# A change to a kernel

A Trainium2 kernel in raw Bass. Each change is traced through the code before it is run; then its result is given, and at the end why.

## The inputs

From the reference program:

~~~python
D_MODEL = 1024
BATCH = 1
SEQ = 256
DEPTH = 2
GRID_W = 64
CTX_LEN = 256
HEAD_DIM = 64
MIX_HEADS = D_MODEL // HEAD_DIM
A_Q_HEADS = MIX_HEADS // 2
A_KV_HEADS = A_Q_HEADS // 4
B_Q_HEADS = MIX_HEADS - A_Q_HEADS
B_KV_HEADS = B_Q_HEADS // 4
WINDOW = 128
BLOCK = 128
NA_ROWS = 8
NA_COLS = 16
NA_QCOLS = 16
NA_KCOLS = NA_QCOLS + NA_COLS
C_HEADS = D_MODEL // (2 * HEAD_DIM)
C_V_DIM = 2 * HEAD_DIM
D_FF = 4 * D_MODEL
ROPE_THETA = 10000.0
EPS = 1e-6
A_QW = A_Q_HEADS * HEAD_DIM
A_KVW = A_KV_HEADS * HEAD_DIM
B_QW = B_Q_HEADS * HEAD_DIM
B_KVW = B_KV_HEADS * HEAD_DIM
EVEN_WIDTHS = (A_QW, A_KVW, A_KVW, B_QW, B_KVW, B_KVW)
EVEN_IN = A_QW + 2 * A_KVW + B_QW + 2 * B_KVW
EVEN_OUT = A_QW + B_QW
C_QKW = C_HEADS * 2 * HEAD_DIM
C_VW = C_HEADS * C_V_DIM
ODD_IN = 2 * C_QKW + C_VW
A_HEADS = 6
A_NOPE = 64
A_ROPE = 32
A_V = 64
Q_LORA = 768
KV_LORA = 256
B_HEADS = 6
DILATED_PATTERNS = ((128, 1), (512, 4), (2048, 16))
C_HEADS_2 = 4
IDX_HEADS = 8
IDX_DIM = 64
def setup_inputs(seed=0):
    out = dict(first_inputs(seed))
    for name, value in second_inputs(seed + 1).items():
        if name != "x":
            out[name + "_2"] = value
    return out
def setup_inputs(seed=0):
    import zlib
    import numpy as np
    out = dict(_drawn_inputs(seed))
    spreads = {}
    factors = {'norm1_g': 5.11,
     'a_sink': 8.0,
     'b_rpb': 8.0,
     'lam_q1': 8.0,
     'lam_k1': 3.142,
     'lam_q2': 3.138,
     'subln_g': 6.192,
     'b_ada_2': 5.642,
     'q_norm_g_2': 8.0,
     'kv_norm_g_2': 8.0}
    for name, (base, spread) in spreads.items():
        noise = np.random.default_rng([zlib.crc32(name.encode()), seed]).standard_normal(out[name].shape)
        drawn = base * np.exp(spread * noise) if base else spread * noise
        out[name] = jnp.asarray(drawn.astype(out[name].dtype))
    for name, factor in factors.items():
        out[name] = (out[name] * factor).astype(out[name].dtype)
    return out
~~~

## The kernel

This version passes the check below. Parts that the changes do not touch are left out, as marked.

~~~python
import math
from contextlib import ExitStack
import concourse.bass as bass
import numpy as np
from concourse import mybir
F32 = mybir.dt.float32
F32R = mybir.dt.float32r
ALU = mybir.AluOpType
ACT = mybir.ActivationFunctionType
AX = mybir.AxisListType
P = 128
D = 1024
KT = D // P
N = 256
SLOTS = 4
TOGETHER = 3
AHEAD = 3
ADA_SLOTS = 4
ADA_N = 256
HID_BANKS = (0, 1, 4, 5)
QUARTERS = 4
NEG = -1.0e30
TAKEN = -3.0e38
TOPK = 64
LAM_INIT = 0.8 - 0.6 * math.exp(-0.3)
ALPHA = 4 ** 0.25
C_ID, C_ONE = 0, 128
C_COS, C_SIN, C_COSM, C_SINM = 256, 512, 768, 1024
C_WIN, C_NBR, C_CAU = 1280, 1792, 2304
C_END = 2688
SWAP = [(m + 16) % 32 for m in range(32)]
P_CV, P_AB, P_N1, P_N2, P_FIN, P_LNG, P_LNB, P_QN, P_KVN, P_SUB, P_SINK, P_LAM = (
    0, 24, 168, 184, 200, 208, 224, 240, 252, 256, 257, 265)
P_END = 269
# ... lines 35 to 38 left out
MLP_UNITS = QUARTERS * 16
# ... lines 40 to 47 left out
UNITS = U_B2 + 2 * B2_UNITS
ADA_GROUPS = 6
ADA_ROWS = ADA_GROUPS * KT
ADA_STEPS = ("ss", "d", "ss", "d", "ss", "s", "s", "", "d", "bb", "bb", "bb", "bb", "bb", "bb", "d")
ADA_TURN = "".join(ADA_STEPS)
ADA_TILES = QUARTERS * len(ADA_TURN)
ADA_UNITS = ADA_ROWS + ADA_TILES
AC_D, AC_S, AC_B, AC_END = 0, 8, 16, 28
LOADED = 3
def ada_step(i):
    a = 2 * KT + KT * (i // 3) + 3 * (i % 3)
    return range(a, a + (2 if i % 3 == 2 else 3))
def program(nc, wall, aall, const, prm, xin, rpb, ali, out):
    with ExitStack() as top:
        def sb(name, shape, dt=F32, scope=top):
            return scope.enter_context(nc.sbuf_tensor(name, shape, dt))
        sems = {}
        def sem(name):
            if name not in sems:
                sems[name] = top.enter_context(nc.semaphore(name))
            return sems[name]
        ps = top.enter_context(nc.psum_tensor("ps", [P, 8, 512], F32))
        X = sb("X", [P, KT, 2 * N])
        raw = sb("raw", [P, SLOTS, 1024])
        whi = sb("whi", [P, SLOTS, 1024], F32R)
        wlo = sb("wlo", [P, SLOTS, 1024], F32R)
        wk1 = sb("wk1", [P, 4, 512])
        wk2 = sb("wk2", [P, 4, 512])
        RS = sb("RS", [P, 512])
        VR = sb("VR", [P, 2, 4])
        LS = sb("LS", [P, 3, 2])
        cst = sb("cst", [P, C_END])
        par = sb("par", [P, P_END])
        ada = sb("ada", [P, 3, 3 * 48])
        SC = sb("SC", [P, 24, 8])
        small = sb("small", [P, 4, 16])
        lam = sb("lam", [P, 8])
        nsink = sb("nsink", [P, 8])
        mhalf = sb("mhalf", [P, 1])
        MO = sb("MO", [P, 2, P])
        ident = cst[:, C_ID:C_ID + P]
        ones = cst[:, C_ONE:C_ONE + P]
        E = wk1[:, :, :].rearrange("p (g r) n -> p g r n", g=2)
        PT = wk2[:, :, :].rearrange("p (g r) n -> p g r n", g=2)
        SQ = wk1
        Y = wk2[:, 0:2, :]
        RB = RS[:, :].rearrange("p (g n) -> p g n", g=4)
        OS = RS[:, 0:N].rearrange("p (g n) -> p g n", g=2)
        DS = RS[:, N:2 * N].rearrange("p (g n) -> p g n", g=2)
        M = wk2[:, 2:4, :]
        SEL = wk2[:, 0, 0:384]
        def RI(h):
            return (wk2 if h < 4 else wk1)[:, h % 4, 0:384]
        b1 = ExitStack()
        Hh = sb("Hh", [P, KT, 2 * N], F32R, b1)
        Hl = sb("Hl", [P, KT, 2 * N], F32R, b1)
        aring = sb("aring", [P, ADA_SLOTS, 1024], F32, b1)
        SB = sb("SB", [P, 3, 1024], F32, b1)
        AC = sb("AC", [P, AC_END], F32, b1)
        AR = sb("AR", [P, ADA_N], F32, b1)
        scs = sb("scs", [P, KT, 32], F32, b1)
        stp = sb("stp", [P, 2, KT, 3], F32, b1)
        s0 = ExitStack()
        Q0 = sb("Q0", [P, 8, 2 * N], F32, s0)
        K0 = sb("K0", [P, 2, 2 * N], F32, s0)
        V0 = sb("V0", [P, 4, N], F32, s0)
        BI = sb("BI", [P, 2, 8, N], F32, s0)
        s0.close()
        s1 = ExitStack()
        Q1 = sb("Q1", [P, 8, N], F32, s1)
        K1 = sb("K1", [P, 8, 2 * N], F32, s1)
        V1 = sb("V1", [P, 4, D], F32, s1)
        s1.close()
        sm = ExitStack()
        HIDh = sb("HIDh", [P, KT, 2 * N], F32R, sm)
        HIDl = sb("HIDl", [P, KT, 2 * N], F32R, sm)
        sm.close()
        b1.close()
        b2 = ExitStack()
        Gh = sb("Gh", [P, KT, N], F32R, b2)
        Gl = sb("Gl", [P, KT, N], F32R, b2)
        QZ = sb("QZ", [P, 5, N], F32, b2)
        KQ = sb("KQ", [P, 9, N], F32, b2)
        V2 = sb("V2", [P, 2, 3 * N], F32, b2)
        GT = sb("GT", [P, KT, N], F32, b2)
        QA = sb("QA", [P, 6, N], F32, b2)
        KA = sb("KA", [P, 6, N], F32, b2)
        VA = sb("VA", [P, 2, 384], F32, b2)
        KK = sb("KK", [P, N], F32, b2)
        KI = sb("KI", [P, N], F32, b2)
        AL = sb("AL", [P, 10, 384], F32, b2)
        WI = sb("WI", [P, 2, 8], F32, b2)
        IX = sb("IX", [P, 384], F32, b2)
        M8 = sb("M8", [P, 16], F32, b2)
        PQ = sb("PQ", [P, 8, N], F32, b2)
# ... lines 143 to 145 left out
        KOFF, KLEN = (0, P), (P, 2 * P)
        class Norm:
            def __init__(self, src, n, T, width, streams, dst, eps=1e-6, keep=None, ready=None,
                         direct=False):
                self.src, self.n, self.T, self.width, self.eps = src, n, T, width, eps
                self.streams = streams
                self.dst = dst
                self.keep = keep
                self.ready = ready
                self.direct = direct
        def adacol(s, v, t):
            return ada[:, v, 48 * s + t:48 * s + t + 1]
        def xt(k, T):
            return X[:, k, 0:T]
        def mod(scale_row, s, v, t0):
            return lambda k: SC[:, scale_row, k:k + 1], lambda k: adacol(s, v, t0 + k)
# ... lines 162 to 164 left out
        def counted(name, base):
            return lambda k: [(name, base + k + 1)]
# ... lines 167 to 175 left out
        for l in range(2):
# ... lines 177 to 180 left out
            norms[f"kv{l}"] = Norm(lambda k, T: PQ[:, 6 + k, 0:T], 2, 256, 256,
                                   [(0, lambda k, l=l: par[:, P_KVN + 2 * l + k:P_KVN + 2 * l + k + 1], None)],
                                   (lambda k: CQh[:, 6 + k, :], lambda k: CQl[:, 6 + k, :]),
                                   ready=lambda k: [], direct=True)
            norms[f"ln{l}"] = Norm(xt, 8, 256, D, [(0, lambda k: SC[:, 9, k:k + 1], lambda k: SC[:, 13, k:k + 1])]
                                   if l == 0 else [], Gd if l == 0 else None, eps=1e-5,
# ... lines 187 to 195 left out
            def __init__(self, T, rope, dst, rest=None, scale=1.0):
                self.T, self.rope = T, rope
                self.dst, self.rest = dst, rest
                self.scale = scale
# ... lines 200 to 202 left out
            def __init__(self, u0, tiles):
                self.u0, self.tiles = u0, tiles
                self.o0, self.r0 = Proj.outs, Proj.ropes
                Proj.outs += len(tiles)
                Proj.ropes += sum(t.rope is not None for t in tiles)
            def rope_index(self, i):
                return self.r0 + sum(t.rope is not None for t in self.tiles[:i])
        def rows(r):
            return slice(64 * r, 64 * r + 64)
        def l0_tile(i):
            if i < 4:
                return Tile(512, "q", Q0[:, i, 0:N], Q0[:, i, N:2 * N], 0.125)
            if i == 4:
                return Tile(512, "q", K0[:, 0, 0:N], K0[:, 0, N:2 * N])
            if i < 9:
                return Tile(512, None, Q0[:, i - 1, :], None, 0.125)
            return Tile(512, None, K0[:, 1, :])
# ... lines 220 to 224 left out
        def b2_tile(i):
            if i < 3 or 6 <= i < 8:
                n = i if i < 3 else i - 3
                return Tile(256, None, QZ[:, n, :], None, 0.125)
            return Tile(256, None, KQ[:, i - 3 if i < 6 else i - 5, :])
        V_L1 = Proj.outs
        Proj.outs += 16
        O_IX = []
# ... lines 233 to 249 left out
            def __init__(self, q, k, nk, bias, v, dst, b0=0, sink=None, diff=False, gate=None):
                self.q, self.k, self.nk, self.bias, self.b0 = q, k, nk, bias, b0
                self.v, self.dst, self.sink, self.diff, self.gate = v, dst, sink, diff, gate
        def two(ap, n):
            return ap[:, None, :].to_broadcast([P, 2, n])
        jobs = []
        for kind in range(2):
# ... lines 257 to 275 left out
        for h in range(8):
            for t in range(2):
                jobs.append(Job(
                    q=[Q1[rows(r), h, P * t:P * t + P] for r in range(2)],
                    k=[K1[rows(r), h, :] for r in range(2)], nk=2 * N, bias=None,
                    v=(lambda kt, r, h=h: V1[:, kt, P * h:P * h + P]),
                    dst=(Hh[:, h, P * t:P * t + P], Hl[:, h, P * t:P * t + P]), diff=True))
        J_L1 = (J_L0[1], len(jobs))
        J_B2 = []
# ... lines 285 to 313 left out
        GJOB = {g: n for n, g in enumerate(g for g in range(len(jobs)) if jobs[g].gate is not None)}
        HL = {}
# ... lines 316 to 321 left out
        def _(sp):
            def weight(u, slot):
                if not isinstance(u, int) or u >= SLOTS:
                    sp.wait_ge(sem("w_lo"), u - (SLOTS - 1))
                src = wall[u] if isinstance(u, int) else wall[bass.ds(u, 1), :, :].rearrange("a p n -> p (a n)")
                sp.dma_start(raw[:, slot, :], src).then_inc(sem(f"w_landed{slot}"), 16)
            def ada_unit(a, slot):
                if not isinstance(a, int) or a >= ADA_SLOTS:
                    sp.wait_ge(sem("a_used"), a - (ADA_SLOTS - 1))
                src = aall[a] if isinstance(a, int) else aall[bass.ds(a, 1), :, :].rearrange("a p n -> p (a n)")
                sp.dma_start(aring[:, slot, :], src).then_inc(sem(f"a_landed{slot}"), 16)
            def mlp_loads(u0, ada=False):
                with sp.Fori(0, QUARTERS) as it:
                    a = ADA_ROWS
                    for j in range(16):
                        weight(16 * it + (u0 + j), (u0 + j) % SLOTS)
                        for _ in ADA_STEPS[j] if ada else ():
                            ada_unit(len(ADA_TURN) * it + a, a % ADA_SLOTS)
                            a += 1
# ... lines 341 to 350 left out
            for u in range(SLOTS, U_L0_MLP + LOADED):
# ... lines 352 to 356 left out
                if i == 2:
                    for qr in range(4):
                        sp.dma_start(BI[64 * (qr % 2):64 * (qr % 2) + 64, qr // 2, :, :],
                                     rpb[:, :, 64 * (3 - qr):64 * (3 - qr) + N]).then_inc(sem("rpb_landed"), 16)
            mlp_loads(U_L0_MLP + LOADED, ada=True)
            for u in range(U_L1 + LOADED, U_L1_MLP):
                weight(u, u % SLOTS)
# ... lines 364 to 381 left out
        def _(act):
            def split_hi(u, slot, lap):
                act.wait_ge(sem(f"w_landed{slot}"), 16 * lap)
                if not isinstance(u, int) or u >= SLOTS:
                    act.wait_ge(sem("w_used"), u - (SLOTS - 1))
                act.activation(whi[:, slot, :], raw[:, slot, :], ACT.Copy).then_inc(sem("w_hi"), 1)
            def ahead(u):
                if u + AHEAD < UNITS:
                    v = u + AHEAD
                    split_hi(v, v % SLOTS, v // SLOTS + 1)
            def ada_rows(g):
                act.wait_ge(sem("a_used"), 8 * g + 8)
                if g:
                    act.wait_ge(sem("ada_tr"), g)
                act.activation(AR[:, :], ps[:, 6, 0:ADA_N], ACT.Copy).then_inc(sem("ar_ready"), 1)
            def square(n, k):
                for name, value in n.ready(k):
                    act.wait_ge(sem(name), value)
                t = n.t0 + k
                if t >= 4:
                    act.wait_ge(sem("sq_used"), t - 3)
                act.activation(SQ[:, t % 4, 0:n.T], n.src(k, n.T), ACT.Square).then_inc(sem("sq"), 1)
            def squares(n):
                for k in range(n.n):
                    square(n, k)
            def his(n):
                for k in range(n.n):
                    act.wait_ge(sem("modded"), n.t0 + k + 1)
                    for c0, _, shift in n.streams:
                        c1 = min(c0 + N, n.T)
                        o, m = n.dst[0](k)[:, c0:c1], M[:, (n.t0 + k) % 2, c0:c1]
                        if shift is None:
                            ins = act.activation(o, m, ACT.Copy)
                        else:
                            ins = act.activation(o, m, ACT.Identity, bias=shift(k))
                    ins.then_inc(sem("nhi"), 1)
# ... lines 418 to 432 left out
            def evac_v(u, o0, dsts):
                act.wait_ge(sem("w_used"), u + 1)
                for t, dst in enumerate(dsts):
                    act.activation(dst, ps[:, (o0 + t) % 4, 0:dst.shape[1]], ACT.Copy).then_inc(sem("proj_out"), 1)
            def attend(j0, j1):
                for s in range(j0, j1 + 6):
# ... lines 439 to 443 left out
                    if j0 <= s - 2 < j1:
                        g = s - 2
                        act.wait_ge(sem("t_done"), g + 1)
                        if g >= 2:
                            act.wait_ge(sem("pv_done"), g - 1)
                        act.activation(PT[:, g % 2, 0, 0:jobs[g].nk], ps[:, 4, 0:jobs[g].nk], ACT.Copy)\
                           .then_inc(sem("ev_a"), 1)
                    if j0 <= s - 4 < j1:
                        g = s - 4
                        act.wait_ge(sem("pv_done"), g + 1)
                        if jobs[g].diff:
                            if g - 2 >= j0:
                                act.wait_ge(sem("sub_tr"), g - 2 - j0 + 1)
                            st = small[:, g % 4, :]
                            act.activation(OS[:, g % 2, :], ps[:, 6 + g % 2, 0:P], ACT.Identity, scale=st[:, 6:7])\
                               .then_inc(sem("sub_o"), 1)
                            act.wait_ge(sem("sub_o"), g - j0 + 1)
                            act.activation(DS[:, g % 2, :], OS[:, g % 2, :], ACT.Square, accum_out=st[:, 11:12])\
                               .then_inc(sem("sub_sq"), 1)
                        else:
# ... lines 464 to 471 left out
                    if s < j1:
                        j = jobs[s]
                        act.wait_ge(sem("m_done"), s + 1)
                        if s >= 2:
                            act.wait_ge(sem("t_done"), s - 1)
                        st = small[:, s % 4, :]
                        if j.sink is not None:
                            act.activation(st[:, 8:10], st[:, 8:10], ACT.Exp)
                        for r in range(2):
                            ins = act.activation(E[:, s % 2, r, 0:j.nk], ps[:, 2 * (s % 2) + r, 0:j.nk], ACT.Exp,
                                                 bias=st[:, 2 + r:3 + r], accum_out=st[:, 4 + r:5 + r])
                        ins.then_inc(sem("x_done"), 1)
            def mlp(u0, h0, T, n):
# ... lines 485 to 501 left out
            def out_proj(u0, n):
                for i in range(KT):
                    ahead(u0 + i)
                    if i:
                        square(n, i - 1)
                square(n, KT - 1)
# ... lines 508 to 612 left out
        def _(dve):
            linked = [0]
            def link(ins):
                linked[0] += 1
                ins.then_inc(sem("dve_link"), 1)
                dve.wait_ge(sem("dve_link"), linked[0])
            def split_lo(u, slot):
                dve.wait_ge(sem("w_hi"), u + 1)
                dve.tensor_tensor(wlo[:, slot, :], raw[:, slot, :], whi[:, slot, :].bitcast(F32), ALU.subtract)\
                   .then_inc(sem("w_lo"), 1)
            def ahead(u):
                if u + AHEAD < UNITS:
                    split_lo(u + AHEAD, (u + AHEAD) % SLOTS)
            def ada_cols(g):
                dve.wait_ge(sem("ada_tr"), g + 1)
                src = ps[:, 7, 0:ADA_N].rearrange("p (c j r) -> p r j c", c=2, j=4)
                t = 8 * g
                for v in range(3):
                    ins = dve.tensor_tensor(ada[:, v, t:t + 8].rearrange("p (j c) -> p j c", j=4), src[:, v, :, :],
                                            par[:, P_AB + t:P_AB + t + 8].rearrange("p (j c) -> p j c", j=4), ALU.add)
                ins.then_inc(sem("ada_ready"), 1)
# ... lines 634 to 652 left out
            def ada_sums(it):
                for v, c, n, t, step in ((0, AC_D, 4, 48, 4), (1, AC_D + 4, 4, 48, 4), (0, AC_S, 8, 64, 8),
                                         (2, AC_B, 12, 96, 12)):
                    ins = dve.tensor_tensor(ada[:, v, bass.ds(step * it + t, n)], AC[:, c:c + n],
                                            par[:, bass.ds(step * it + (P_AB + t), n)], ALU.add)
                ins.then_inc(sem("ada_ready"), 1)
                dve.wait_ge(sem("ada_ready"), it + (ADA_GROUPS + 1))
            def scale_row(row, s, v, t0, gain):
                src = ada[:, v, 48 * s + t0:48 * s + t0 + 8]
                if gain is None:
                    link(dve.tensor_scalar(SC[:, row, :], src, 1.0, None, ALU.add))
                else:
                    link(dve.scalar_tensor_tensor(SC[:, row, :], src, 1.0, par[:, gain:gain + 8], ALU.add, ALU.mult))
            def variance(n):
                dve.wait_ge(sem("sq_used"), n.t0 + n.n)
                tt = n.T // P
                dve.tensor_scalar(VR[:, 0, 0:tt], ps[:, 7, 0:2 * tt:2], 1.0 / n.width, n.eps, ALU.mult, ALU.add)\
                   .then_inc(sem("var"), 1)
            def centre(lo, hi):
                for k in range(lo, hi):
                    ins = dve.scalar_tensor_tensor(xt(k, N), ps[:, 6, 0:N], 1.0 / D, xt(k, N), ALU.mult, ALU.subtract)
                return ins
            def deviation(n):
                dve.wait_ge(sem("sq_used"), n.t0 + n.n)
                mean, less, var = (LS[:, i, :] for i in range(3))
                link(dve.tensor_scalar(mean, ps[:, 7, 4:8:2], 1.0 / D, None, ALU.mult))
                link(dve.tensor_tensor(less, mean, ps[:, 7, 4:8:2], ALU.mult))
                link(dve.scalar_tensor_tensor(var, ps[:, 7, 0:4:2], D * n.eps, less, ALU.add, ALU.subtract))
                dve.tensor_scalar(VR[:, 0, 0:2], var, D * n.eps, 1.0 / D, ALU.max, ALU.mult).then_inc(sem("var"), 1)
            def modulate(n):
                root = ps[:, 7, :]
                def lo(k):
                    dve.wait_ge(sem("nhi"), n.h0 + k + 1)
                    m = M[:, (n.t0 + k) % 2, :]
                    for c0, _, shift in n.streams:
                        c1 = min(c0 + N, n.T)
                        h, o = n.dst[0](k)[:, c0:c1].bitcast(F32), n.dst[1](k)[:, c0:c1]
                        if shift is None:
                            ins = dve.tensor_tensor(o, m[:, c0:c1], h, ALU.subtract)
                        else:
                            ins = dve.scalar_tensor_tensor(o, m[:, c0:c1], shift(k), h, ALU.add, ALU.subtract)
                    ins.then_inc(sem("nlo"), 1)
# ... lines 695 to 712 left out
            def kept(n, lo, hi):
                gain, bias = n.keep
                for k in range(lo, hi):
                    ins = dve.scalar_tensor_tensor(xt(k, N), xt(k, N), SC[:, gain, k:k + 1], ps[:, 7, 0:N],
                                                   ALU.mult, ALU.mult)
                if bias is not None:
                    link(ins)
                    for k in range(lo, hi):
                        ins = dve.tensor_scalar(xt(k, N), xt(k, N), SC[:, bias, k:k + 1], None, ALU.add)
                ins.then_inc(sem("kept"), hi - lo)
            def rope(pr, i):
                t = pr.tiles[i]
                r = pr.rope_index(i)
                n, s = (128, C_SIN) if t.rope == "q" else (96, C_SINM)
                dve.wait_ge(sem("proj_out"), pr.o0 + i + 1)
                if r >= 2:
                    dve.wait_ge(sem("rope_out"), r - 1)
                swapped = wk1[0:n, 2 + r % 2, 0:N]
                link(dve.stream_shuffle(swapped, wk1[0:n, r % 2, 0:N], SWAP))
                link(dve.tensor_tensor(swapped, swapped, cst[0:n, s:s + N], ALU.mult))
                dve.wait_ge(sem("rope_cos"), r + 1)
                dve.tensor_tensor(t.dst, wk1[0:n, r % 2, N:2 * N], swapped, ALU.add).then_inc(sem("rope_out"), 1)
            def steps(pr, lo, hi):
                for i in range(lo, hi):
                    ahead(pr.u0 + i)
                    if i and pr.tiles[i - 1].rope:
                        rope(pr, i - 1)
                if hi == len(pr.tiles) and pr.tiles[-1].rope:
                    rope(pr, hi - 1)
            def attend(j0, j1):
                for s in range(j0, j1 + (6 if jobs[j0].diff else 4)):
                    if j0 <= s - 6 < j1 and jobs[s - 6].diff:
                        g = s - 6
                        dve.wait_ge(sem("sub_hi"), g - j0 + 1)
                        dve.scalar_tensor_tensor(jobs[g].dst[1], ps[:, 5, 0:P], SC[:, 12, 0:1],
                                                 jobs[g].dst[0].bitcast(F32), ALU.mult, ALU.subtract)\
                           .then_inc(sem("sub_lo"), 1)
                    if s < j1:
                        j = jobs[s]
                        st = small[:, s % 4, :]
                        dve.wait_ge(sem("s_done"), s + 1)
                        b0 = 2 * (s % 2)
                        if j.bias is not None:
                            w = ps[:, b0:b0 + 2, j.b0:j.b0 + j.bias.shape[2]]
                            link(dve.tensor_tensor(w, w, j.bias, ALU.add))
                        top = dve.tensor_reduce(st[:, 2:4], ps[:, b0:b0 + 2, 0:j.nk], AX.X, ALU.max, negate=True)
                        if j.sink is not None:
                            link(top)
                            link(dve.tensor_tensor(st[:, 2:4], st[:, 2:4], nsink[:, j.sink:j.sink + 2], ALU.min))
                            top = dve.tensor_tensor(st[:, 8:10], st[:, 2:4], nsink[:, j.sink:j.sink + 2], ALU.subtract)
                        top.then_inc(sem("m_done"), 1)
                    if j0 <= s - 1 < j1:
                        g = s - 1
                        j = jobs[g]
                        st = small[:, g % 4, :]
                        dve.wait_ge(sem("x_done"), g + 1)
                        if j.sink is not None:
                            link(dve.tensor_tensor(st[:, 4:6], st[:, 4:6], st[:, 8:10], ALU.add))
                        ins = dve.reciprocal(st[:, 6:8], st[:, 4:6])
                        if not j.diff:
                            ins.then_inc(sem("rc_done"), 1)
                        else:
                            link(ins)
                            link(dve.scalar_tensor_tensor(st[:, 10:11], st[:, 4:5], st[:, 7:8], lam[:, 4:5],
                                                          ALU.mult, ALU.mult))
                            e0, e1 = E[:, g % 2, 0, 0:j.nk], E[:, g % 2, 1, 0:j.nk]
                            dve.scalar_tensor_tensor(e0, e1, st[:, 10:11], e0, ALU.mult, ALU.add)\
                               .then_inc(sem("normed"), 1)
                    if j0 <= s - 2 < j1 and not jobs[s - 2].diff:
                        g = s - 2
                        dve.wait_ge(sem("t_done"), g + 1)
                        if g >= 2:
                            dve.wait_ge(sem("pv_done"), g - 1)
                        dve.tensor_copy(PT[:, g % 2, 1, 0:jobs[g].nk], ps[:, 5, 0:jobs[g].nk]).then_inc(sem("ev_v"), 1)
                    if j0 <= s - 4 < j1 and not jobs[s - 4].diff:
                        g = s - 4
                        j = jobs[g]
                        if j.gate is None:
                            dve.wait_ge(sem("row_out"), HL[g])
                        else:
                            dve.wait_ge(sem("row_gated"), GJOB[g] + 1)
                        if g - 2 >= j0:
                            dve.wait_ge(sem("o_lo"), HL[g - 2])
                        dve.tensor_tensor(MO[:, g % 2, :], ps[:, 6 + g % 2, 0:P],
                                          RB[:, g % 2 + (2 if j.gate is not None else 0), :], ALU.mult)\
                           .then_inc(sem("o_m"), 1)
            def index_heads(l, p):
                if p == 0:
                    dve.wait_ge(sem("proj_out"), O_IX[l])
                    link(dve.tensor_scalar(WI[:, :, :], V2[:, :, P:P + 8], 8 ** -0.5, None, ALU.mult))
                for h in (2 * p, 2 * p + 1):
                    dve.wait_ge(sem("proj_out"), O_IX[l] + h + 1)
                    for t in range(2):
                        sl = slice(KOFF[t], KOFF[t] + KLEN[t])
                        base = IX[:, sl] if h else cst[:, C_CAU + KOFF[t]:C_CAU + KOFF[t] + KLEN[t]]
                        ins = dve.scalar_tensor_tensor(IX[:, sl], RI(h)[:, sl], WI[:, t, h:h + 1], base,
                                                       ALU.mult, ALU.add)
                    if h % 2 == 0:
                        link(ins)
                ins.then_inc(sem("ix_used"), 1)
                dve.wait_ge(sem("ix_used"), 4 * l + p + 1)
            def topk_round(l, p):
                ws = [IX[:, KOFF[t]:KOFF[t] + KLEN[t]] for t in range(2)]
                for t in range(2):
                    ins = dve.max(M8[:, 8 * t:8 * t + 8], ws[t])
                link(ins)
                for t in range(2):
                    ins = dve.match_replace(ws[t], M8[:, 8 * t:8 * t + 8], ws[t], TAKEN)
                link(ins)
                if p == TOPK // 8 - 1:
                    dve.tensor_scalar(SEL, IX[:, :], -2.0e38, NEG, ALU.is_gt, ALU.mult).then_inc(sem("sel_done"), 1)
            def add_out(u0, o0, add):
                for i in range(KT):
                    ahead(u0 + i)
                    dve.wait_ge(sem("w_used"), u0 + i + 1)
                    add(i, ps[:, i % 4, :]).then_inc(sem("out_added"), 1)
            def gated(s, t0, T):
                def add(i, bank):
                    for v in range(T // N):
                        x = X[:, i, N * v:N * v + N]
                        ins = dve.scalar_tensor_tensor(x, bank[:, N * v:N * v + N], adacol(s, v, t0 + i), x,
                                                       ALU.mult, ALU.add)
                    return ins
                return add
            def mlp(u0, h0, T, s, ada=False):
                with dve.Fori(0, QUARTERS) as it:
                    def lo(j):
                        dve.wait_ge(sem("hid_h"), 8 * it + (h0 + j + 1))
                        dve.tensor_tensor(HIDl[:, j, 0:T], M[:, j % 2, 0:T], HIDh[:, j, 0:T].bitcast(F32),
                                          ALU.subtract).then_inc(sem("hid"), 1)
# ... lines 843 to 866 left out
            dve.wait_ge(sem("silu_e"), 1)
            link(dve.tensor_scalar(stp[:, 1, :, :], stp[:, 0, :, :], 1.0, None, ALU.add))
            link(dve.reciprocal(stp[:, 0, :, :], stp[:, 1, :, :]))
            dve.tensor_tensor(scs[:, :, 0:3], par[:, P_CV:P_CV + 24].rearrange("p (k v) -> p k v", v=3),
                              stp[:, 0, :, :], ALU.mult).then_inc(sem("scs_ready"), 1)
            link(dve.tensor_scalar(nsink[:, :], par[:, P_SINK:P_SINK + 8], -1.0, None, ALU.mult))
            dve.tensor_tensor(lam[:, 0:2], par[:, P_LAM:P_LAM + 2], par[:, P_LAM + 2:P_LAM + 4], ALU.mult)\
               .then_inc(sem("lam_prod"), 1)
            dve.tensor_scalar(SC[:, 12, 0:1], par[:, P_SUB:P_SUB + 1], 1.0 - LAM_INIT, None, ALU.mult)
            link(dve.tensor_scalar(par[:, P_LNG:P_LNB], par[:, P_LNG:P_LNB], -1.0, None, ALU.mult))
            dve.tensor_scalar(SC[:, 14, :], par[:, P_FIN:P_FIN + 8], ALPHA, None, ALU.mult)
            dve.tensor_scalar(SC[:, 15, :], par[:, P_LNG:P_LNG + 8], ALPHA, None, ALU.mult)
            link(dve.tensor_scalar(SC[:, 16, :], par[:, P_LNB:P_LNB + 8], ALPHA, None, ALU.mult))
            dve.wait_ge(sem("lam_e"), 1)
            link(dve.tensor_tensor(lam[:, 4:5], lam[:, 3:4], lam[:, 2:3], ALU.subtract))
            link(dve.tensor_scalar(lam[:, 4:5], lam[:, 4:5], -LAM_INIT, None, ALU.add))
            variance(norms["l0a"])
            ada_cols(0)
# ... lines 885 to 908 left out
            modulate(norms["l0b"])
            mlp(U_L0_MLP, 0, 512, 0, ada=True)
            dve.wait_ge(sem("ada_ready"), ADA_GROUPS + QUARTERS)
            scale_row(4, 1, 0, 8, P_N1 + 8)
# ... lines 913 to 926 left out
            scale_row(13, 2, 2, 32, P_LNB)
            link(dve.tensor_tensor(SC[:, 13, :], SC[:, 13, :], ada[:, 2, 120:128], ALU.add))
            scale_row(10, 2, 2, 16, None)
            scale_row(11, 2, 2, 40, None)
            variance(norms["fin"])
            modulate(norms["fin"])
            for l in range(2):
# ... lines 934 to 964 left out
                def add(i, bank, l=l):
                    x = X[:, i, 0:N]
                    return dve.scalar_tensor_tensor(x, bank[:, 0:N], SC[:, 10 + l, i:i + 1], x, ALU.mult, ALU.add)
# ... lines 968 to 970 left out
                deviation(norms[f"ln{l}"])
                link(centre(2, KT))
                modulate(norms[f"ln{l}"])
        @block.gpsimd
        def _(pool):
            def root(dst, src, T):
                return pool.tensor_tensor(dst, src, mhalf[:, 0:1].to_broadcast([P, T]), ALU.pow)
            def inverse(n):
                pool.wait_ge(sem("var"), n.idx + 1)
                root(VR[:, 1, 0:n.T // P], VR[:, 0, 0:n.T // P], n.T // P).then_inc(sem("rstd"), 1)
            def roots(n):
                if not n.direct:
                    acc = RS[:, 0:n.T]
                    pool.wait_ge(sem("sq_used"), n.t0)
                    for k in range(1, n.n - 1):
                        t = n.t0 + k
                        pool.wait_ge(sem("sq"), t + 1)
                        prev = acc if k > 1 else SQ[:, n.t0 % 4, 0:n.T]
                        pool.tensor_tensor(acc, prev, SQ[:, t % 4, 0:n.T], ALU.add)\
                            .then_inc(sem("sq_used"), 2 if k == 1 else 1)
                        pool.wait_ge(sem("sq_used"), t + 1)
                inverse(n)
# ... lines 993 to 1005 left out
            def sub_roots(j0, j1):
                for g in range(j0, j1):
                    st = small[:, g % 4, :]
                    pool.wait_ge(sem("sub_sq"), g - j0 + 1)
                    pool.tensor_scalar(st[:, 12:13], st[:, 11:12], 1.0 / P, 1e-6, ALU.mult, ALU.add)\
                        .then_inc(sem("sub_var"), 1)
                    pool.wait_ge(sem("sub_var"), g - j0 + 1)
                    root(st[:, 13:14], st[:, 12:13], 1).then_inc(sem("sub_rs"), 1)
                    pool.wait_ge(sem("sub_rs"), g - j0 + 1)
                    pool.tensor_scalar(DS[:, g % 2, :], ident, st[:, 13:14], None, ALU.mult)\
                        .then_inc(sem("sub_diag"), 1)
            def cosines(pr):
                for i, t in enumerate(pr.tiles):
                    if t.rope is None:
                        continue
                    r = pr.rope_index(i)
                    n, c = (128, C_COS) if t.rope == "q" else (96, C_COSM)
                    pool.wait_ge(sem("proj_out"), pr.o0 + i + 1)
                    if r >= 2:
                        pool.wait_ge(sem("rope_out"), r - 1)
                    pool.tensor_tensor(wk1[0:n, r % 2, N:2 * N], wk1[0:n, r % 2, 0:N], cst[0:n, c:c + N], ALU.mult)\
                        .then_inc(sem("rope_cos"), 1)
# ... lines 1028 to 1032 left out
            for t in range(2):
                ins = pool.tensor_tensor(BI[:, t, :, :], BI[:, t, :, :],
                                         cst[:, None, C_NBR + N * t:C_NBR + N * t + N].to_broadcast([P, 8, N]), ALU.add)
            ins.then_inc(sem("rpb_done"), 1)
            attend(*J_L0)
# ... lines 1038 to 1043 left out
            for l in range(2):
# ... lines 1045 to 1048 left out
                pool.wait_ge(sem("rope_out"), p_a[l].r0 + 1)
                pool.tensor_copy(KA[64:96, :, :], KK[64:96, None, :].to_broadcast([32, 6, N])).then_inc(sem("kr_done"), 1)
                pool.wait_ge(sem("kr_done"), l + 1)
                pool.wait_ge(sem("sel_done"), l + 1)
                pool.wait_ge(sem("ali_landed"), 16 * (10 + 4 * l))
                pool.tensor_tensor(AL[:, 6:10, :], AL[:, 6:10, :], SEL[:, None, :].to_broadcast([P, 4, 384]), ALU.add)\
                    .then_inc(sem("sb_done"), 1)
                cosines(p_uq[l])
# ... lines 1057 to 1070 left out
        def _(pe):
            def mm3(o, a, b, first, last):
                pe.matmul(o, a[0], b[0], start=first, stop=False)
                pe.matmul(o, a[0], b[1], start=False, stop=False)
                return pe.matmul(o, a[1], b[0], start=False, stop=last)
            def wtile(slot, c0, n):
                return whi[:, slot, c0:c0 + n], wlo[:, slot, c0:c0 + n]
            def ada_mm(a, kt, slot, lap, g):
                pe.wait_ge(sem(f"a_landed{slot}"), 16 * lap)
                if kt == 0 and g:
                    pe.wait_ge(sem("ar_ready"), g)
                n = ADA_N
                for j in range(4):
                    ins = pe.matmul(ps[32 * j:32 * j + 32, 6, 0:n], scs[:, kt, :],
                                    aring[:, slot, n * j:n * j + n], start=(kt == 0), stop=(kt == KT - 1))
                ins.then_inc(sem("a_used"), 1)
            def ada_turn(g):
                pe.wait_ge(sem("ar_ready"), g + 1)
                if g:
                    pe.wait_ge(sem("ada_ready"), g)
                for c in range(ADA_N // P):
                    ins = pe.transpose(ps[:, 7, P * c:P * c + P], AR[:, P * c:P * c + P], ident)
                ins.then_inc(sem("ada_tr"), 1)
            def sums(n):
# ... lines 1095 to 1098 left out
                def part(sq, first, last):
                    for t in range(n.T // P):
                        ins = pe.matmul(ps[:, 7, 2 * t:2 * t + 2], sq[:, P * t:P * t + P], ones[:, 0:2],
                                        start=first and t == 0, stop=last and t == n.T // P - 1)
                    return ins
# ... lines 1104 to 1107 left out
                else:
                    pe.wait_ge(sem("sq_used"), n.t0 + n.n - 1)
                    part(RS, True, False)
                    pe.wait_ge(sem("sq"), n.t0 + n.n)
                    part(SQ[:, (n.t0 + n.n - 1) % 4, :], False, True).then_inc(sem("sq_used"), 1)
            def moments(n, l):
                def part(c, x, first, last):
                    for t in range(2):
                        ins = pe.matmul(ps[:, 7, c + 2 * t:c + 2 * t + 2], x[:, P * t:P * t + P], ones[:, 0:2],
                                        start=first and t == 0, stop=last and t == 1)
                    return ins
                pe.wait_ge(sem("tile_summed"), 6 * (l + 1))
                part(4, RS[:, 0:N], True, False)
                pe.matmul(ps[:, 6, 0:N], ones, RS[:, 0:N], start=True, stop=False)
                pe.wait_ge(sem("sq_used"), n.t0 + n.n - 1)
                part(0, RS[:, N:2 * N], False, False)
                pe.wait_ge(sem("out_added"), 24 + 8 * l)
                pe.matmul(ps[:, 6, 0:N], ones, xt(KT - 1, N), start=False, stop=True)
                part(4, xt(KT - 1, N), False, False).then_inc(sem("mean_sum"), 1)
                pe.wait_ge(sem("sq"), n.t0 + n.n)
                part(0, SQ[:, (n.t0 + n.n - 1) % 4, 0:N], False, True).then_inc(sem("sq_used"), 1)
            def spread(n):
                pe.wait_ge(sem("rstd"), n.idx + 1)
                for t in range(n.T // P):
                    ins = pe.transpose(ps[:, 7, P * t:P * t + P], VR[:, 1, t:t + 1].to_broadcast([P, P]), ident)
                ins.then_inc(sem("spread"), 1)
            def project(pr, lo, hi, x, kts=KT, ready=None, after=None):
# ... lines 1135 to 1137 left out
                for group in groups:
# ... lines 1139 to 1142 left out
                    for k in range(kts):
                        if group[0] == 0 and ready is not None:
                            pe.wait_ge(sem("nlo"), ready + k + 1)
                        for i in group:
                            T = pr.tiles[i].T
# ... lines 1148 to 1169 left out
            def attend(j0, j1):
                for s in range(j0, j1 + (5 if jobs[j0].diff else 3)):
                    if s < j1:
                        j = jobs[s]
                        if s - j0 >= 2:
                            pe.wait_ge(sem("x_done"), s - 1)
                        for r in range(2):
                            ins = pe.matmul(ps[:, 2 * (s % 2) + r, 0:j.nk], j.q[r], j.k[r], start=True, stop=True)
                        ins.then_inc(sem("s_done"), 1)
                    if j0 <= s - 2 < j1:
                        g = s - 2
                        j = jobs[g]
                        if j.diff:
                            pe.wait_ge(sem("normed"), g - J_L1[0] + 1)
                        else:
                            pe.wait_ge(sem("x_done"), g + 1)
                        if g > j0:
                            pe.wait_ge(sem("ev_a"), g)
                            if not j.diff:
                                pe.wait_ge(sem("ev_v"), HL[g - 1])
                        for r in range(1 if j.diff else 2):
                            for kt in range(j.nk // P):
                                ins = pe.transpose(ps[:, 4 + r, P * kt:P * kt + P], E[:, g % 2, r, P * kt:P * kt + P], ident)
                        ins.then_inc(sem("t_done"), 1)
                    if j0 <= s - 3 < j1:
                        g = s - 3
                        j = jobs[g]
                        nkt = j.nk // P
                        if g - 2 >= j0:
                            if j.diff:
                                pe.wait_ge(sem("sub_sq"), g - 2 - J_L1[0] + 1)
                            else:
                                pe.wait_ge(sem("o_m"), HL[g - 2])
                        if j.diff:
                            pe.wait_ge(sem("ev_a"), g + 1)
                            for kt in range(nkt):
                                ins = pe.matmul(ps[:, 6 + g % 2, 0:P], PT[:, g % 2, 0, P * kt:P * kt + P], j.v(kt, 0),
                                                start=(kt == 0), stop=(kt == nkt - 1))
                        else:
                            pe.wait_ge(sem("rc_done"), HL[g])
                            for r in range(2):
                                pe.matmul(ps[64 * r:64 * r + 64, 6 + g % 2, P:2 * P],
                                          small[:, g % 4, 6 + r:7 + r].to_broadcast([P, 64]), ident,
                                          start=True, stop=True)
                            pe.wait_ge(sem("ev_a"), g + 1)
                            pe.wait_ge(sem("ev_v"), HL[g])
                            for kt in range(nkt):
                                for r in range(2):
                                    ins = pe.matmul(ps[64 * r:64 * r + 64, 6 + g % 2, 0:P], j.v(kt, r),
                                                    PT[:, g % 2, r, P * kt:P * kt + P],
                                                    start=(kt == 0), stop=(kt == nkt - 1))
                        ins.then_inc(sem("pv_done"), 1)
                    if j0 <= s - 5 < j1 and jobs[s - 5].diff:
                        g = s - 5
                        pe.wait_ge(sem("sub_diag"), g - j0 + 1)
                        if g > j0:
                            pe.wait_ge(sem("sub_lo"), g - j0)
                        pe.matmul(ps[:, 5, 0:P], OS[:, g % 2, :], DS[:, g % 2, :], start=True, stop=True)\
                          .then_inc(sem("sub_tr"), 1)
            def project_out(u0, o0, T, x):
                for i in range(KT):
                    u = u0 + i
                    pe.wait_ge(sem("w_lo"), u + 1)
                    if i >= 4:
                        pe.wait_ge(sem("out_added"), o0 + i - 3)
                    for k in range(KT):
                        ins = mm3(ps[:, i % 4, 0:T], wtile(u % SLOTS, P * k, P), (x[0](k)[:, 0:T], x[1](k)[:, 0:T]),
                                  k == 0, k == KT - 1)
                    ins.then_inc(sem("w_used"), 1)
            def mlp(u0, h0, T, ready):
                with pe.Fori(0, QUARTERS) as it:
                    for group in [range(0, TOGETHER)] + [range(j, j + 1) for j in range(TOGETHER, 16)]:
                        for j in group:
                            pe.wait_ge(sem("w_lo"), 16 * it + (u0 + j + 1))
                            i = j - 8
                            if j in range(4, 8):
                                pe.wait_ge(sem("hid"), 8 * it + (2 + h0 + j - 3))
                            elif i >= 2:
                                pe.wait_ge(sem("mlp_added"), 8 * it + (1 + h0 + i - 1))
                            elif i >= 0:
                                pe.wait_ge(sem("mlp_added"), 8 * it + (1 + h0))
                        for k in range(KT):
                            if group[0] == 0:
# ... lines 1253 to 1265 left out
            def ada_static(a):
                ada_mm(a, a % KT, a % ADA_SLOTS, a // ADA_SLOTS + 1, a // KT)
            pe.wait_ge(sem("cst_landed"), 16)
            pe.wait_ge(sem("lam_prod"), 1)
            pe.matmul(ps[:, 5, 0:2], ones, lam[:, 0:2], start=True, stop=True).then_inc(sem("lam_sum"), 1)
            pe.wait_ge(sem("scs_ready"), 1)
            for v in range(3):
                if v == 2:
                    pe.wait_ge(sem("lam_e"), 1)
                for kt in range(KT):
                    ins = pe.matmul(ps[:, 2 * v + kt // 4, P * (kt % 4):P * (kt % 4) + P],
                                    scs[:, kt, v:v + 1].to_broadcast([P, P]), ident, start=True, stop=True)
                ins.then_inc(sem("sb_ps"), 1)
            for a in range(2 * KT):
# ... lines 1280 to 1287 left out
            def ada_between(i):
                if i >= 4 and i % 3 == 1:
                    ada_turn(1 + i // 3)
                for a in ada_step(i):
                    ada_static(a)
# ... lines 1293 to 1321 left out
            for l in range(2):
# ... lines 1323 to 1335 left out
                for h in range(8):
                    o = O_IX[l] + h
                    pe.wait_ge(sem("proj_out"), o - 3)
                    q, ki = KQ[rows(h % 2), 5 + h // 2, :], KI[rows(h % 2), :]
                    pe.matmul(ps[:, o % 4, 0:P], q[:, 0:P], ki[:, 0:P], start=True, stop=True)
                    pe.matmul(ps[:, o % 4, P:3 * P], q[:, P:2 * P], ki, start=True, stop=True).then_inc(sem("ix_ps"), 1)
                for c in range(1, 3):
                    values(u0 + 23 + 2 * c, V_B2[l] + 8 + 2 * c, 2, Gx)
# ... lines 1344 to 1373 left out
def feature_units(w):
    k, n = w.shape
    u = w.reshape(k // P, P, n // P, P).transpose(2, 1, 0, 3).reshape(n // P, P, k)
    return np.concatenate([u, np.zeros((n // P, P, 1024 - k), w.dtype)], axis=2) if k < 1024 else u
def value_units(w):
    c = w.shape[1] // N
    return w.reshape(2, 4, P, c, N).transpose(3, 0, 2, 1, 4).reshape(2 * c, P, 1024)
def mlp_units(w1, w2):
    parts = []
    for q in range(QUARTERS):
        parts += [feature_units(w1[:, 1024 * q:1024 * q + 1024]), feature_units(w2[1024 * q:1024 * q + 1024, :])]
    return np.concatenate(parts)
def one_unit(parts):
    row = np.concatenate(parts, axis=1)
    return np.concatenate([row, np.zeros((P, 1024 - row.shape[1]), row.dtype)], axis=1)[None]
def cols(v):
    return v.reshape(-1, P).T
PAIRS = [0, 4, 1, 5, 2, 6, 3, 7]
# ... lines 1392 to 1395 left out
    def pair(w):
        return w.reshape(1024, 8, 64)[:, PAIRS].reshape(1024, 512)
# ... lines 1398 to 1416 left out
def ada_stream(a):
    rows = a["ada_w"][0].reshape(KT, P, ADA_GROUPS, 1024).transpose(2, 0, 1, 3).reshape(ADA_ROWS, P, 1024)
    tiles = np.concatenate([a["ada_w"][1], a["w_ada_2"][0], a["w_ada_2"][1]], axis=1).T.reshape(ADA_TILES, P, 1024)
    order = []
    for q in range(QUARTERS):
        at = {"d": 4 * q, "s": 16 + 8 * q, "b": 48 + 12 * q}
        for kind in ADA_TURN:
            order.append(at[kind])
            at[kind] += 1
    return np.concatenate([rows, tiles[order]])
# ... lines 1427 to 1476 left out
def tokens(x):
    return x.reshape(N, KT, P).transpose(2, 1, 0)
def kernel(**inputs):
# ... lines 1480 to 1493 left out
    args = [nc.dram_tensor(k, v.shape, mybir.dt.from_np(v.dtype), kind="ExternalInput").ap() for k, v in arrays.items()]
    out = nc.dram_tensor("out", (P, KT, N), F32, kind="ExternalOutput").ap()
# ... lines 1496 to 1499 left out
~~~

## The check

Each version is built for the chip and then run in the instruction-level simulator with its race detector on. The run must end, and the outputs must be finite and agree with the reference within bounds. A version can fail by a data race, a semaphore race, a deadlock, NaN or inf, wrong values, a read of memory that it has not written, or a refusal by the build. The simulator fills memory that was never written with NaN and refuses most reads of bytes that still belong to an earlier tile.

## Change 1, to the kernel above

~~~diff
--- before.py
+++ after.py
@@ -85,6 +85,7 @@
         nsink = sb("nsink", [P, 8])
         mhalf = sb("mhalf", [P, 1])
         MO = sb("MO", [P, 2, P])
+        RC = sb("RC", [P, 3, P])
         ident = cst[:, C_ID:C_ID + P]
         ones = cst[:, C_ONE:C_ONE + P]
         E = wk1[:, :, :].rearrange("p (g r) n -> p g r n", g=2)
@@ -768,11 +769,13 @@
                         dve.wait_ge(sem("x_done"), g + 1)
                         if j.sink is not None:
                             link(dve.tensor_tensor(st[:, 4:6], st[:, 4:6], st[:, 8:10], ALU.add))
-                        ins = dve.reciprocal(st[:, 6:8], st[:, 4:6])
                         if not j.diff:
-                            ins.then_inc(sem("rc_done"), 1)
+                            if g >= 3:
+                                dve.wait_ge(sem("pv_done"), g - 2)
+                            dve.reciprocal(RC[:, g % 3, :].rearrange("p (r n) -> p r n", r=2),
+                                           st[:, 4:6, None].to_broadcast([P, 2, 64])).then_inc(sem("rc_done"), 1)
                         else:
-                            link(ins)
+                            link(dve.reciprocal(st[:, 6:8], st[:, 4:6]))
                             link(dve.scalar_tensor_tensor(st[:, 10:11], st[:, 4:5], st[:, 7:8], lam[:, 4:5],
                                                           ALU.mult, ALU.mult))
                             e0, e1 = E[:, g % 2, 0, 0:j.nk], E[:, g % 2, 1, 0:j.nk]
@@ -1207,10 +1210,7 @@
                                                 start=(kt == 0), stop=(kt == nkt - 1))
                         else:
                             pe.wait_ge(sem("rc_done"), HL[g])
-                            for r in range(2):
-                                pe.matmul(ps[64 * r:64 * r + 64, 6 + g % 2, P:2 * P],
-                                          small[:, g % 4, 6 + r:7 + r].to_broadcast([P, 64]), ident,
-                                          start=True, stop=True)
+                            pe.transpose(ps[:, 6 + g % 2, P:2 * P], RC[:, g % 3, :], ident)
                             pe.wait_ge(sem("ev_a"), g + 1)
                             pe.wait_ge(sem("ev_v"), HL[g])
                             for kt in range(nkt):
~~~

### Trace

1. Hunks in order.
 - Allocation: new SBUF tensor `RC`, [128, 3, 128] F32, in the top scope, 1536 bytes per partition.
 - DVE `attend`, job g = s-1: a non-diff job gains `wait_ge(pv_done, g - 2)` for g >= 3. Its reciprocal now reads `st[:, 4:6]` broadcast to [128, 2, 64], writes `RC[:, g % 3, :]` and increments `rc_done`. A diff job keeps the [P, 2] reciprocal into `st[:, 6:8]`, wrapped in `link`.
 - PE `attend`, job g = s-3: two 64-row matmuls into `ps[..., 6 + g % 2, P:2P]` become one transpose of `RC[:, g % 3, :]` into the same 128 columns.

2. Space. The printed top scope holds 65536 (X, raw, whi, wlo) + 16384 (wk1, wk2) + 2048 (RS) + 56 (VR, LS) + 10752 (cst) + 1076 (par) + 1728 (ada) + 768 (SC) + 256 (small) + 68 (lam, nsink, mhalf) + 1024 (MO) = 99696 bytes. With RC it is 101232. Scope b1 holds 32768 + 16384 + 12288 + 112 + 1024 + 1024 + 192 = 63792. Scopes s0 and s1 are 40960 each and share a place. The peak is 205984. The Trainium skill's SBUF page gives about 208 KiB usable, so about 6,800 bytes remain. Scope b2 prints 87680 bytes; with the top that is 188912, leaving about 23,900 for lines 143 to 145, which are left out. `CQh` and `CQl`, indexed up to tile 7 at width 256, would take 16384 of them. No overflow follows from printed lines.

3. Is the arithmetic the same? The old matmul had lhsT = the column `small[:, g%4, 6+r]` repeated 64 times and rhs = `ident`. It gave out[m, n] = 1/sum_r[n] for each of 64 rows m, in partitions 64r to 64r+63. The new RC holds RC[p, 64r + i] = 1/st[p, 4+r], through the `(r n)` rearrangement with r = 2. Its transpose gives out[64r + i, p] = 1/st[p, 4+r]. Row 10 holds head 0's reciprocals and row 100 holds head 1's, both by query. The values and places agree.

4. Are the operands legal? `st` is [P, 16], so `st[:, 4:6, None]` is [P, 2, 1] and broadcasts to [P, 2, 64] with a zero last step. The output view is [P, 2, 64], contiguous within partitions. Both lie in SBUF, start at partition 0 and are fp32. The transpose has an fp32 [128, 128] input, fp32 `ident` and fp32 PSUM output, the form that `pe.transpose(ps[:, 7, P * c:...], AR[...], ident)` also uses. It covers 512 bytes of one bank. All 128 x 128 elements of the slot are written first, so no NaN filler is read.

5. Does the reciprocal see finished inputs? `st[:, 4:6]` comes from ACT's `accum_out`, whose second activation increments `x_done`. DVE waits `x_done >= g + 1`. With a sink, the addition into the same columns is inside `link`, which waits for its completion. For a diff job, `link(dve.reciprocal(...))` precedes the reader of `st[:, 7:8]`, the same order as before.

6. Does PE see a finished RC? Each non-diff job increments `rc_done` once, as before, now attached to the instruction that writes RC. PE waits `rc_done >= HL[g]` immediately before the transpose. HL's construction is partly left out, but the increment count has not changed.

7. Is a slot of RC overwritten while still read? Jobs 0, 1, 2 write slots 0, 1, 2 with no wait and no prior reader. Job 3 writes slot 0 after `pv_done >= 1`. That increment is on job 0's last PV matmul, issued after job 0's transpose. The Trainium skill's TensorE page says matmuls start and complete in program order, and a transpose is a matmul, so job 0's RC read has ended. In general g-3's increment brings `pv_done` to g-2, exactly the awaited value. Job 9 uses slot 0 last held by job 6, and waits for 7. `pv_done` counts every job by global index, diff ones included, since its increment is outside the diff branch. The count also holds at the start of a later section, where g-3 can belong to a previous one.

8. Can the new wait close a cycle? At DVE step s it needs PV of job s-4, which PE issues in its step s-1. That PV needs `rc_done` for s-4 (DVE step s-3), `ev_v` for s-4 (DVE step s-2) and `o_m` for s-6 (DVE step s-2), all issued before. It needs `ev_a` for s-4, from ACT step s-2. The earlier part of PE step s-1 needs `x_done` up to job s-3, whose `m_done` belongs to DVE step s-3, and scores need no later DVE work. For s < j1, DVE has already waited `s_done >= s + 1`, which PE raises after that PV. In the tail, s = j1 with g = j1-1, PV(j1-4) belongs to PE step j1-1 and has the same inputs. No cycle appears. With j0 = 0, step 4 (g = 3) needs PV(0) from PE step 3, whose inputs come from DVE steps 1 and 2.

9. Does PSUM bank 6 + g%2 gain a hazard? Before the transpose PE waits `o_m >= HL[g-2]`. DVE's `MO` multiplication carries that increment and itself follows `row_out` or `row_gated`, so the evacuation and the DVE read of job g-2 are over. The ACT evacuation lines are partly left out in `attend`. The printed PE order still places the write before `pv_done`. The partitions and columns touched equal the old two matmuls'. The first two jobs of a section skip the wait as the removed writes did at identical addresses; no footprint is added.

10. Do the accumulation bits change the results? The transpose writes columns 128 to 255 and opens no sum that must continue. PV for r = 0 and r = 1 then starts with `start=(kt == 0)` in separate quadrant pairs. The PSUM page says that such a start clears bits, not data, so the spread reciprocals stay, and columns 0 to 127 are overwritten on each first product.

11. Is a removed write still wanted? `st[:, 6:8]` is no longer written for non-diff jobs. Its printed readers, the ACT `scale=st[:, 6:7]` and DVE `st[:, 7:8]`, are in diff branches, which still write it. The printed non-diff reader was the removed matmul. `ins` is not used afterwards in that DVE block.

12. Does reuse of `small` weaken? The reciprocal still reads `st[:, 4:6]` at the same place on DVE. ACT refills the slot for job g+4 only after `m_done >= g + 5`, signalled four DVE steps after job g's own. Removing PE's read of `small` takes away a reader and adds none.

13. Weighing: no fault was found. The riskiest new access is the DVE write of `RC[:, g % 3, :]` over a slot PE transposes; `dve.wait_ge(sem("pv_done"), g - 2)` closes it with the exact count. The remaining uncertainty lies in the unprinted b2 lines and the unprinted row evacuation. The forecast is a pass.

Verdict before the run: it passes the check (chance of passing: 90 in 100).

### Result

The version passed the check. It also gave the right result on a Trainium2 chip.

## Why change 1 passed

A near version failed with a data race:

~~~text
RaceCondition: Single-core race (core 0)
WRITE(RC) without proper synchronization with prior op READ(RC) which is PE instruction #1022, but this WRITE is only synchronized with PE instructions through #1021.
Prior Instruction I-8618 :  PE Matmult wait:S[rc_done]>=29 out=[dt.float32@ps_set+3200:[[4096, 128], [1, 128]]] in=[dt.float32@cst_set:[[2688, 128], [1, 128]], dt.float32@RC_set+128:[[384, 128], [1, 128]]] start_tensor_calc=True stop_tensor_calc=True is_transpose=True tile_size=(128, 128) tile_position=(0, 0) 
[cut]
~~~

From that version to this one:

~~~diff
--- before.py
+++ after.py
@@ -771,4 +771,6 @@
                             link(dve.tensor_tensor(st[:, 4:6], st[:, 4:6], st[:, 8:10], ALU.add))
                         if not j.diff:
+                            if g >= 3:
+                                dve.wait_ge(sem("pv_done"), g - 2)
                             dve.reciprocal(RC[:, g % 3, :].rearrange("p (r n) -> p r n", r=2),
                                            st[:, 4:6, None].to_broadcast([P, 2, 64])).then_inc(sem("rc_done"), 1)
~~~

RC has three slots, and job g rewrites the one job g-3 used. While scores are still being issued, an older wait orders this. DVE step g+1 waits `s_done` up to g+2, and PE raises that value after the transpose in its step g.

At the end of a section, `if s < j1` is false and that wait is absent. The latest PE work that DVE has then waited for is the E transposes of job j1-3: DVE waits `t_done >= j1 - 2` in its step j1-1, and `x_done` for job j1-1 proves no more, since ACT waits for the same count. PE issues those E transposes in its step j1-1, after the scores and just before the RC transpose of job j1-4. `dve.wait_ge(sem("pv_done"), g - 2)` closes the gap. It is reached only by job g-3's last PV matmul, issued after its transpose, and the TensorE page says matmuls complete in program order.

The near version lacks exactly these two added lines. Its message names a WRITE of RC against a PE transpose READ at `RC_set+128` (slot 1), with output `ps_set+3200` (bank 6, column 128) and `rc_done>=29`. If all earlier jobs are non-diff, that reader is job 28. The unnamed writer is then likely job 31, the last of a 32-job first section, though the section length is not printed. "only synchronized with PE instructions through #1021" fits: DVE's knowledge stops at the last E transpose behind `t_done`, one PE instruction before the RC transpose. The deciding rule comes from the code, the completion order from a skill page, and the race from the message. The near version's chip behaviour is not run.

The trace in hindsight. The forecast was right. Step 7 decided it: slot g % 3, previous reader g-3, and an awaited count of g-2 that the PV increment after that transpose meets exactly. Step 8 adds that for s < j1 `s_done` already orders DVE after that PV, and it treats the tail separately. It uses this only against deadlock and does not say that the new wait is indispensable in the tail. Recounted, the totals 101232, 205984 and 188912 stand. Steps 2, 6 and 9 rested partly on left-out lines: the remaining b2 tensors, the construction of HL, and the row evacuation. The pass settles that the build has room and that the simulator finds no race or deadlock there; the correct chip result agrees on values.

To carry over. When a change adds a ring buffer that one engine writes and another reads, check slot reuse separately in the pipeline's tail, where waits under `if s < j1` disappear, and require a semaphore raised after the old slot's reader.
